# A change to a kernel

A Trainium2 kernel in Tile. Each change is traced through the code before it is run; then its result is given, and at the end why.

## The inputs

From the reference program:

~~~python
D_MODEL = 1024
BATCH = 1
SEQ = 512
DEPTH = 2
EXPAND = 2
MIX_WIDTH = EXPAND * D_MODEL
GMLP_WIDTH = MIX_WIDTH // 2
GMLP_GROUPS = 4
GMLP_GROUP_DIM = GMLP_WIDTH // GMLP_GROUPS
GMLP_CHUNK = 128
ATTN_WIDTH = MIX_WIDTH // 2
HEAD_DIM = 128
N_Q_HEADS = ATTN_WIDTH // HEAD_DIM
N_KV_HEADS = 2
GQA_GROUP = N_Q_HEADS // N_KV_HEADS
KV_WIDTH = N_KV_HEADS * HEAD_DIM
WINDOW = 128
ATTN_BLOCK = 128
HGRN_WIDTH = MIX_WIDTH
HGRN_HEAD_DIM = 128
HGRN_HEADS = HGRN_WIDTH // HGRN_HEAD_DIM
HGRN_CHUNK = 64
EPS = 1e-6
N_EVEN = (DEPTH + 1) // 2
N_ODD = DEPTH // 2
EVEN_SPLITS = [GMLP_WIDTH, GMLP_WIDTH, GMLP_WIDTH, ATTN_WIDTH, KV_WIDTH, KV_WIDTH, ATTN_WIDTH]
ODD_SPLITS = [HGRN_WIDTH] * 5
IN_EVEN = sum(EVEN_SPLITS)
IN_ODD = sum(ODD_SPLITS)
kernel_name = "hybrid_gmlp_swa_hgrn2_encoder"
F32 = jnp.float32
_first_inputs = setup_inputs
_narrow_inputs = setup_inputs
~~~

The reference program's inputs, by name, type and shape:

~~~text
x: float32 [1, 512, 1024]
norm_g_even: float32 [1, 1024]
w_in_even: float32 [1, 1024, 5632]
gmlp_ln_g: float32 [1, 1024]
gmlp_ln_b: float32 [1, 1024]
gmlp_w_s: float32 [1, 4, 128, 128]
gmlp_b_s: float32 [1, 4, 128]
attn_sink: float32 [1, 8]
w_out_even: float32 [1, 2048, 1024]
norm_g_odd: float32 [1, 1024]
w_in_odd: float32 [1, 1024, 10240]
hgrn_gamma_fwd: float32 [2, 2048]
hgrn_gamma_bwd: float32 [2, 2048]
hgrn_head_norm_g: float32 [1, 2048]
w_out_odd: float32 [1, 2048, 1024]
final_norm_g: float32 [1024]
~~~

## The kernel

This version passes the check below. Parts that the changes do not touch are left out, as marked.

~~~python
from collections import deque
from contextlib import ExitStack
import concourse.bass as bass
import concourse.tile as tile
from concourse import mybir
from concourse.bass import ts
from concourse.masks import make_identity
from concourse._compat import with_exitstack
F32 = mybir.dt.float32
F32R = mybir.dt.float32r
BF16 = mybir.dt.bfloat16
I32 = mybir.dt.int32
AF = mybir.ActivationFunctionType
ALU = mybir.AluOpType
AX = mybir.AxisListType
P = 128
S = 512
NT = 4
D = 1024
KT = 8
EPS = 1e-6
HEADS = 16
NQ = 8
SCALE = 128 ** -0.5
FAR = 1e30
SLOT = 8
WARM = 10
class Weights:
    def __init__(self, tc, pool, dma_ahead, split_ahead, raw_bufs, bufs):
        self.tc, self.nc, self.pool = tc, tc.nc, pool
        self.dma_ahead, self.split_ahead = dma_ahead, split_ahead
        self.raw_bufs, self.bufs = raw_bufs, bufs
        self.src, self.raw, self.ready = [], {}, {}
        self.n_dma = self.n_split = self.n_used = 0
        self.halved = 0
    def add(self, ap):
        self.src.append(ap)
    def _dma(self):
        ap = self.src[self.n_dma]
        t = self.pool.tile(list(ap.shape), F32, tag="wraw", name="wraw", bufs=self.raw_bufs)
        if self.n_dma < self.halved:
            for j in range(2):
                self.nc.sync.dma_start(out=t[:, j], in_=ap[:, j])
        else:
            self.nc.sync.dma_start(out=t, in_=ap)
        self.raw[self.n_dma] = t
        self.n_dma += 1
    def _split(self):
        i = self.n_split
        raw = self.raw.pop(i)
        hi = self.pool.tile(list(raw.shape), F32R, tag="whi", name="whi", bufs=self.bufs)
        lo = self.pool.tile(list(raw.shape), F32R, tag="wlo", name="wlo", bufs=self.bufs)
        parts = [slice(0, 1), slice(1, 2)] if i < self.halved else [slice(None)]
        for j in parts:
            self.nc.scalar.copy(hi[:, j], raw[:, j])
            self.nc.vector.tensor_tensor(out=lo[:, j], in0=raw[:, j], in1=hi[:, j].bitcast(F32), op=ALU.subtract)
        self.ready[i] = (hi, lo)
        self.n_split += 1
    def dma(self, n):
        for _ in range(n):
            self._dma()
    def split(self, n):
        for _ in range(n):
            self._split()
    def ahead(self):
        n = len(self.src)
        while self.n_dma < min(n, self.n_used + self.dma_ahead):
            self._dma()
        while self.n_split < min(n, self.n_used + self.split_ahead):
            self._split()
    def take(self):
        self.n_used += 1
        self.ahead()
        return self.ready.pop(self.n_used - 1)
@with_exitstack
def tile_encoder(ctx, tc, x, xT, nge, wie, lng, lnb, ws, bs, sink, woe, ngo, wio, gaf, gab, hng, woo, fng, out):
    nc = tc.nc
    x = x[0]
    out = out[0]
    wie, woe, wio, woo = wie[0], woe[0], wio[0], woo[0]
    cp = ctx.enter_context(tc.tile_pool(name="const", bufs=1))
    wp = ctx.enter_context(tc.tile_pool(name="weights", bufs=1))
    act = ctx.enter_context(tc.tile_pool(name="acts", bufs=1))
    pm = ctx.enter_context(tc.tile_pool(name="pm", bufs=4, space=bass.MemoryType.PSUM))
    pq = ctx.enter_context(tc.tile_pool(name="pq", bufs=4, space=bass.MemoryType.PSUM))
    def mm_bank():
        return pm.tile([P, 512], F32, tag="mm", name="mm")
    def sm_bank():
        return pq.tile([P, 512], F32, tag="sm", name="sm")
    W = Weights(tc, wp, dma_ahead=7, split_ahead=3, raw_bufs=4, bufs=4)
    OU, OV, OZA, OQ, OKV, OZB = 0, 1024, 2048, 3072, 4096, 4608
    def cols(w, c0, n):
        return w[:, c0:c0 + n].rearrange("(k p) n -> p k n", p=P)
    def add_tcols(w, c0):
        W.add(cols(w, c0, P))
    def add_nat(w, c0, n=512):
        kp = 1024 // n
        for j in range(KT // kp):
            W.add(cols(w[kp * j * P:kp * (j + 1) * P], c0, n))
    def add_out(w, k0, nk=4):
        for nh in range(2):
            for j in range(nk // 2):
                r0 = (k0 + 2 * j) * P
                W.add(cols(w[r0:r0 + 2 * P], nh * 512, 512))
    xs = [act.tile([P, D], F32, tag=f"x{t}", name=f"x{t}") for t in range(NT)]
    def load_x(t):
        nc.sync.dma_start(out=xs[t], in_=x[ts(t, P), :])
    small = ctx.enter_context(tc.tile_pool(name="small", bufs=4))
    ident = cp.tile([P, P], F32, tag="ident", name="ident")
    mhalf = cp.tile([P, 4], F32, tag="mhalf", name="mhalf")
    def rstd_of(ss, n, scale, name):
        v = small.tile([P, n], F32, tag=name + "v", name=name + "v")
        nc.vector.tensor_scalar(out=v, in0=ss, scalar1=scale, scalar2=EPS, op0=ALU.mult, op1=ALU.add)
        return inv_sqrt(v, n, name)
    def inv_sqrt(v, n, name):
        r = small.tile([P, n], F32, tag=name + "r", name=name + "r")
        nc.gpsimd.tensor_tensor(out=r, in0=v, in1=mhalf[:, :n], op=ALU.pow)
        return r
    hhi = act.tile([P, KT, S], F32R, tag="hhi", name="hhi")
    hlo = act.tile([P, KT, S], F32R, tag="hlo", name="hlo")
    halves = [slice(0, 512), slice(512, 1024)]
    def square_half(t, nh, ss, scratch):
        nc.scalar.activation(scratch, xs[t][:, halves[nh]], AF.Square, scale=1.0 / 32, accum_out=ss[:, nh:nh + 1])
    def rstd_halves(ss, name):
        v = small.tile([P, 1], F32, tag=name + "v", name=name + "v")
        nc.vector.tensor_scalar(out=v, in0=ss[:, 0:1], scalar1=ss[:, 1:2], scalar2=EPS, op0=ALU.add, op1=ALU.add)
        return inv_sqrt(v, 1, name)
    def norm_to_hT(t, g, h, ss, wait=0):
# ... lines 129 to 131 left out
        if wait:
            yield wait
        for kq in range(2):
            ps = sm_bank()
# ... lines 136 to 143 left out
    side, waiting = [], deque()
    count = [0]
    def tick():
        while waiting and len(side) < 3:
            side.append([waiting.popleft(), 1])
        for job in list(side):
            job[1] -= 1
            if job[1] <= 0:
                try:
                    job[1] = next(job[0])
                except StopIteration:
                    side.remove(job)
    def spawn(gen, delay=1):
        if len(side) < 3:
            side.append([gen, delay])
        else:
            waiting.append(gen)
    def tick_until(cond):
        while not cond():
            assert side or waiting
            tick()
    def mm3(ps, ops):
        n = len(ops)
        for i, (l, r) in enumerate(ops):
            nc.tensor.matmul(ps, lhsT=l, rhs=r, start=(i == 0), stop=(i == n - 1))
            count[0] += 1
            if count[0] % SLOT == 0:
                tick()
    def t_block():
        whi, wlo = W.take()
        ps = mm_bank()
        ops = []
        for k in range(KT):
            ops += [(whi[:, k], hhi[:, k]), (whi[:, k], hlo[:, k]), (wlo[:, k], hhi[:, k])]
        mm3(ps, ops)
        return ps
    def nat_blocks(evac, n=512):
        kp = 1024 // n
        pieces = [W.take() for _ in range(KT // kp)]
        for t in range(NT):
            tick_until(lambda: t in normed)
            ps = mm_bank()
            ops = []
            for k in range(KT):
                whi, wlo = pieces[k // kp]
                a, b = hhi[:, k, ts(t, P)], hlo[:, k, ts(t, P)]
                ops += [(a, whi[:, k % kp]), (a, wlo[:, k % kp]), (b, whi[:, k % kp])]
            mm3(ps[:, :n], ops)
            evac(t, ps)
    def first_block(evac, feed):
        banks = [mm_bank() for _ in range(NT)]
# ... lines 195 to 205 left out
        for t in range(NT):
            evac(t, banks[t])
    def out_blocks(acat, done=None):
        nk = len(acat)
        if done is None:
            order = [(nh, t) for nh in range(2) for t in range(NT)]
        else:
            order = [(nh, t) for t in range(NT) for nh in range(2)]
        pieces = {}
        for nh, t in order:
            if nh not in pieces:
                pieces[nh] = [W.take() for _ in range(nk // 2)]
            ps = mm_bank()
            ops = []
            for k in range(nk):
                ahi, alo = acat[k]
                whi, wlo = pieces[nh][k // 2]
                a, b = ahi[:, ts(t, P)], alo[:, ts(t, P)]
                ops += [(a, whi[:, k % 2]), (a, wlo[:, k % 2]), (b, whi[:, k % 2])]
            mm3(ps, ops)
            xv = xs[t][:, ts(nh, 512)]
            nc.vector.tensor_tensor(out=xv, in0=ps, in1=xv, op=ALU.add)
            if done is not None:
                done(t, nh)
    def act_pair():
        return [act.tile([P, S], F32R, tag=n, name=n, bufs=8) for n in ("ahi", "alo")]
    def split_act(src):
        ahi, alo = act_pair()
        nc.scalar.copy(ahi, src)
        nc.vector.tensor_tensor(out=alo, in0=src, in1=ahi.bitcast(F32), op=ALU.subtract)
        return ahi, alo
    add_nat(wie, OV)
    add_nat(wie, OV + 512)
    for j in range(2):
        add_tcols(wie, OKV + j * P)
    add_nat(wie, OKV + 256, 256)
    plan0 = [("head", h) for h in range(6)] + [("out", 8)] + [("head", 6), ("head", 7), ("gate", 0), ("gate", 1), ("out", 12)]
    plan0 += [("gate", c) for c in range(2, 8)] + [("out", 0), ("out", 4)]
    for kind, i in plan0:
        if kind == "head":
            add_tcols(wie, OQ + i * P)
            add_tcols(wie, OZB + i * P)
        elif kind == "gate":
            add_tcols(wie, OZA + i * P)
            add_tcols(wie, OU + i * P)
        else:
            add_out(woe, i)
    HW = 2048
    OQ1, OF1, OB1, OI1, OZ1 = 0, HW, 2 * HW, 3 * HW, 4 * HW
    for J in range(4):
        add_nat(wio, OI1 + J * 512)
        add_nat(wio, OZ1 + J * 512)
        if J in (1, 2):
            add_out(woo, 4 * (J - 1))
        for h in range(4 * J, 4 * J + 4):
            add_tcols(wio, OQ1 + h * P)
            add_tcols(wio, OF1 + h * P)
            add_tcols(wio, OB1 + h * P)
    add_out(woo, 8, 2)
    add_out(woo, 10, 4)
    add_out(woo, 14, 2)
    with ExitStack() as c0:
        l0 = c0.enter_context(tc.tile_pool(name="l0", bufs=1, reuse_waits="tile"))
        def run(gen):
            for _ in gen:
                pass
        xk = [l0.tile([P, 3, S], F32, tag="pr", name="xk", bufs=2), l0.tile([P, 3, S], F32, tag="pr", name="xk", bufs=2),
              l0.tile([P, 2, S], F32, tag="pThi", name="xk")]
        xk = [xk[k // 3][:, k % 3] for k in range(KT)]
        gcol = l0.tile([P, KT], F32, tag="gcol", name="gcol")
        nc.scalar.dma_start(out=gcol, in_=nge)
        W.halved = 2
        warm = l0.tile([P, S], BF16, tag="mxd", name="warm", bufs=1)
        nc.vector.memset(warm, 0.5)
        wps = sm_bank()
        for _ in range(WARM):
            nc.tensor.matmul(wps, lhsT=warm[:, :P], rhs=warm, start=True, stop=True)
        def load_xk(k):
            nc.sync.dma_start(out=xk[k], in_=xT[k])
        def split_xk(k):
            nc.scalar.activation(hhi[:, k], xk[k], AF.Copy, scale=gcol[:, k:k + 1])
            nc.vector.scalar_tensor_tensor(out=hlo[:, k], in0=xk[k], scalar=gcol[:, k:k + 1],
                                           in1=hhi[:, k].bitcast(F32), op0=ALU.mult, op1=ALU.subtract)
        for j in range(4):
            load_xk(2 * j)
            W.dma(1)
            load_xk(2 * j + 1)
        for t in range(NT):
            load_x(t)
        nc.gpsimd.memset(mhalf, -0.5)
        make_identity(nc, ident)
        def bcast(row, n, tag):
            t = l0.tile([P, n], F32, tag=tag, name=tag)
            nc.sync.dma_start(out=t, in_=row.partition_broadcast(P))
            return t
# ... lines 301 to 305 left out
        wsn = l0.tile([P, 4, P], F32, tag="mxd", name="wsn", bufs=1)
        nc.sync.dma_start(out=wsn, in_=ws[0].rearrange("g t s -> t g s"))
        rq = l0.tile([P, NT], F32, tag="rq", name="rq")
        rq2 = l0.tile([P, NT], F32, tag="rq2", name="rq2")
        rT = l0.tile([P, S], F32, tag="rT", name="rT")
        def token_scales():
            ss = l0.tile([P, NT], F32, tag="ss0", name="ss0")
            junk = l0.tile([P, D], F32, tag="pTlo", name="junk")
# ... lines 314 to 318 left out
            rb = l0.tile([P, NT, P], F32, tag="pTlo", name="rb")
# ... lines 320 to 324 left out
        dist = l0.tile([P, 384], F32, tag="dist", name="dist")
        def prep_dist():
            nc.gpsimd.iota(dist, pattern=[[1, 384]], base=-128, channel_multiplier=-1,
                           allow_small_or_imprecise_dtypes=True)
            ndist = l0.tile([P, 384], F32, tag="mxd", name="ndist")
            nc.vector.tensor_scalar(out=ndist, in0=dist, scalar1=-1.0, scalar2=None, op0=ALU.mult)
            nc.vector.tensor_tensor(out=dist, in0=dist, in1=ndist, op=ALU.max)
            nc.gpsimd.affine_select(out=dist, in_=dist, pattern=[[1, 384]], compare_op=ALU.is_ge,
                                    fill=FAR, base=0, channel_multiplier=-1)
            nc.gpsimd.affine_select(out=dist, in_=dist, pattern=[[-1, 384]], compare_op=ALU.is_ge,
                                    fill=FAR, base=256, channel_multiplier=1)
        wsT = l0.tile([P, 4, P], F32, tag="wsT", name="wsT")
        def prep_ws():
            ps = sm_bank()
            for g in range(4):
                nc.tensor.transpose(ps[:, ts(g, P)], wsn[:, g], ident)
            nc.scalar.copy(wsT.rearrange("p g t -> p (g t)"), ps)
        va = [l0.tile([P, D], F32, tag=f"va{t}", name=f"va{t}") for t in range(NT)]
        st = [l0.tile([P, 2, 6], F32, tag=f"st{t}", name=f"st{t}") for t in range(NT)]
        def layer_norm(t):
            mv = small.tile([P, 2], F32, tag="mv", name="mv")
            nc.vector.bn_aggr(out=mv, in_=st[t])
            v = small.tile([P, 1], F32, tag="lnv", name="lnv")
            nc.vector.tensor_scalar(out=v, in0=mv[:, 1:2], scalar1=rq2[:, t:t + 1], scalar2=EPS, op0=ALU.mult, op1=ALU.add)
            r = inv_sqrt(v, 1, "ln")
            nc.gpsimd.tensor_tensor(out=r, in0=r, in1=rq[:, t:t + 1], op=ALU.mult)
            yield 2
            nc.vector.tensor_scalar(out=va[t], in0=va[t], scalar1=mv[:, 0:1], scalar2=r, op0=ALU.subtract, op1=ALU.mult)
            nc.vector.tensor_tensor(out=va[t], in0=va[t], in1=lngb, op=ALU.mult)
            nc.gpsimd.tensor_tensor(out=va[t], in0=va[t], in1=lnbb, op=ALU.add)
        def evac_va(nh):
            def f(t, ps):
                nc.scalar.copy(va[t][:, ts(nh, 512)], ps)
                nc.vector.bn_stats(out=st[t][:, nh], in_=ps)
                if nh == 1:
                    spawn(layer_norm(t))
            return f
        def feed(j):
            with tc.manual_schedule(engines={mybir.EngineType.Activation, mybir.EngineType.DVE}):
                split_xk(2 * j)
                W.split(1)
                split_xk(2 * j + 1)
# ... lines 367 to 370 left out
        nat_blocks(evac_va(1))
        def split_psum(hi, lo, ps, scale=None):
            if scale is None:
                nc.scalar.copy(hi, ps)
                nc.vector.tensor_tensor(out=lo, in0=ps, in1=hi.bitcast(F32), op=ALU.subtract)
            else:
                nc.scalar.activation(hi, ps, AF.Copy, scale=scale)
                nc.vector.scalar_tensor_tensor(out=lo, in0=ps, scalar=scale, in1=hi.bitcast(F32), op0=ALU.mult, op1=ALU.subtract)
        ps_k = t_block()
        tick_until(lambda: not side and not waiting)
        kThi = l0.tile([P, 2, S], F32R, tag="kThi", name="kThi")
        kTlo = l0.tile([P, 2, S], F32R, tag="lngb", name="kTlo")
        vhi = l0.tile([P, NT, 256], F32R, tag="vhi", name="vhi")
        vlo = l0.tile([P, NT, 256], F32R, tag="lnbb", name="vlo")
        for j in range(2):
            ps = t_block() if j else ps_k
            kt = l0.tile([P, S], F32, tag="zt", name="kt", bufs=2)
# ... lines 388 to 391 left out
        KEYS = {0: (0, 2), 1: (0, 3), 2: (1, 4), 3: (2, 4)}
        def attention(h, qhi, qlo, zs):
            kv = h // 4
            pr = l0.tile([P, NT, 384], F32, tag="pr", name="pr", bufs=2)
            mx = small.tile([P, NT], F32, tag="mx", name="mx")
            bias = l0.tile([P, 384], F32, tag="bias", name="bias")
# ... lines 398 to 417 left out
            nm = small.tile([P, NT], F32, tag="nm", name="nm")
            nc.vector.tensor_scalar(out=nm, in0=mx, scalar1=sinkb[:, h:h + 1], scalar2=-1.0, op0=ALU.max, op1=ALU.mult)
            se = small.tile([P, NT], F32, tag="se", name="se")
            nc.scalar.activation(se, nm, AF.Exp, bias=sinkb[:, h:h + 1])
            sm = small.tile([P, NT], F32, tag="smx", name="smx")
# ... lines 423 to 427 left out
            rd = small.tile([P, NT], F32, tag="rd", name="rd")
# ... lines 429 to 434 left out
            pThi = l0.tile([P, NT, 384], F32R, tag="pThi", name="pThi")
            pTlo = l0.tile([P, NT, 384], F32R, tag="pTlo", name="pTlo")
# ... lines 437 to 455 left out
        def silu_from(ps, pool, tag, bufs, dt=F32):
            z = pool.tile([P, S], F32, tag=tag, name=tag, bufs=bufs)
            zt = pool.tile([P, S], F32, tag="zt", name="zt", bufs=2)
            nc.vector.tensor_tensor(out=zt, in0=ps, in1=rT, op=ALU.mult)
            nc.scalar.activation(z, zt, AF.Sigmoid)
            nc.gpsimd.tensor_tensor(out=z, in0=zt, in1=z, op=ALU.mult)
            return z
        def head(h):
            ps = t_block()
            qhi = l0.tile([P, S], F32R, tag="qhi", name="qhi", bufs=2)
            qlo = l0.tile([P, S], F32R, tag="qlo", name="qlo", bufs=2)
            split_psum(qhi, qlo, ps, SCALE)
            ps = t_block()
            zs = silu_from(ps, l0, "zb", 2)
            spawn(attention(h, qhi, qlo, zs), 2)
        def mixer(c, zs):
            g = c // 2
            ps = sm_bank()
            for n in range(NT):
                nc.tensor.matmul(ps[:, ts(n, P)], lhsT=va[n][:, ts(c, P)], rhs=wsT[:, g], start=True, stop=True)
            mxd = l0.tile([P, NT, P], F32, tag="mxd", name="mxd", bufs=1)
            nc.vector.tensor_tensor(out=mxd, in0=ps.rearrange("p (n t) -> p n t", n=NT),
                                    in1=bsb[:, ts(g, P)].unsqueeze(1).broadcast_to([P, NT, P]), op=ALU.add)
            mv = mxd.rearrange("p n t -> p (n t)")
            nc.gpsimd.tensor_tensor(out=zs, in0=zs, in1=mv, op=ALU.mult)
            acat[c] = split_act(zs)
            yield 1
        def gate(c):
            ps = t_block()
            zs = silu_from(ps, l0, "za", 2)
            ps = t_block()
            nc.gpsimd.tensor_tensor(out=zs, in0=zs, in1=rT, op=ALU.mult)
            nc.vector.tensor_tensor(out=zs, in0=ps, in1=zs, op=ALU.mult)
            spawn(mixer(c, zs), 2)
        def emit_out(i, done=None):
            tick_until(lambda: all(k in acat for k in range(i, i + 4)))
            out_blocks([acat[k] for k in range(i, i + 4)], done)
        for kind, i in plan0[:-1]:
            {"head": head, "gate": gate, "out": emit_out}[kind](i)
        tick_until(lambda: not side and not waiting)
    l1 = ctx.enter_context(tc.tile_pool(name="l1", bufs=1, reuse_waits="tile"))
    rows = l1.tile([80, P], F32, tag="rows", name="rows")
    for d, gsrc in enumerate((gaf, gab)):
        nc.gpsimd.dma_start(out=rows[32 * d:32 * d + 32], in_=gsrc.rearrange("l (h d) -> (l h) d", d=P))
    nc.gpsimd.dma_start(out=rows[64:80], in_=hng[0].rearrange("(h d) -> h d", d=P))
    gm = l1.tile([P, 80], F32, tag="gm", name="gm")
    pt = sm_bank()
    nc.tensor.transpose(pt[:, :80], rows, ident[:80, :80])
    nc.vector.tensor_copy(gm, pt[:, :80])
    hg = gm[:, 64:80]
    gv = gm[:, :64].rearrange("p (d l h) -> p d l h", d=2, l=2)
    mx = l1.tile([P, 2, 1, HEADS], F32, tag="gmx", name="gmx")
    nc.vector.tensor_tensor(out=mx, in0=gv[:, :, 0:1], in1=gv[:, :, 1:2], op=ALU.max)
    nc.vector.tensor_tensor(out=gv, in0=gv, in1=mx.broadcast_to([P, 2, 2, HEADS]), op=ALU.subtract)
    nc.scalar.activation(gm[:, :64], gm[:, :64], AF.Exp)
    nc.vector.tensor_tensor(out=mx, in0=gv[:, :, 0:1], in1=gv[:, :, 1:2], op=ALU.add)
    nc.vector.reciprocal(mx, mx)
    nc.vector.tensor_tensor(out=gv, in0=gv, in1=mx.broadcast_to([P, 2, 2, HEADS]), op=ALU.mult)
    lb = l1.tile([P, 2, 1, HEADS], F32, tag="lb", name="lb")
    oml = l1.tile([P, 2, 1, HEADS], F32, tag="oml", name="oml")
    noml = l1.tile([P, 2, 1, HEADS], F32, tag="noml", name="noml")
    nc.vector.tensor_tensor(out=lb, in0=gv[:, :, 0:1], in1=gv[:, :, 1:2], op=ALU.add)
    nc.vector.tensor_tensor(out=lb, in0=lb, in1=gv[:, :, 0:1], op=ALU.subtract)
    nc.vector.tensor_scalar(out=oml, in0=lb, scalar1=-1.0, scalar2=1.0, op0=ALU.mult, op1=ALU.add)
    nc.vector.tensor_scalar(out=noml, in0=lb, scalar1=1.0, scalar2=-1.0, op0=ALU.mult, op1=ALU.add)
    reset = l1.tile([P, 16, 65], BF16, tag="reset", name="reset")
    nc.gpsimd.memset(reset, 1.0)
    nc.gpsimd.memset(reset[:, :, 0:1], 0.0)
    H = P // 2
    mk = l1.tile([P, P], F32, tag="mk", name="mk")
    mx_ = l1.tile([P, H], F32, tag="mkx", name="mkx")
    nc.gpsimd.memset(mk, 1.0)
    nc.gpsimd.memset(mx_, 1.0)
    for m, w, lo_, sgn, base in ((mk, P, 0, 1, 0), (mk, P, H, -1, H), (mx_, H, 0, -1, 0), (mx_, H, H, 1, 0)):
        v = m[lo_:lo_ + H]
        nc.gpsimd.affine_select(out=v, in_=v, pattern=[[sgn, w]], compare_op=ALU.is_ge, fill=0.0, base=base,
                                channel_multiplier=-sgn)
    mkb = mk.unsqueeze(1).broadcast_to([P, 2, P])
    mxb = mx_.unsqueeze(1).broadcast_to([P, 2, H])
    gain1 = l1.tile([P, D], F32, tag="zv", name="gain1", bufs=2)
    nc.sync.dma_start(out=gain1, in_=ngo[0].partition_broadcast(P))
    g1 = [gain1[:, cs] for cs in halves]
    ht = l1.tile([P, 2, D], F32, tag="iv", name="ht", bufs=2)
    normed.clear()
    sst = {}
    def next_norm(t, nh):
        if nh == 0:
            sst[t] = small.tile([P, 2], F32, tag="ss", name="ss")
        square_half(t, nh, sst[t], ht[:, t % 2, halves[nh]])
        if nh == 1:
            spawn(norm_to_hT(t, g1, ht[:, t % 2], sst[t], 2))
    emit_out(4, next_norm)
    acat1 = {}
    def hgrn(h, sq, sg, iv, zv):
        hl = h % 4
        pause = (7, 1, 1, 1, 1, 4) if h >= 14 else (8, 2, 2, 3, 2, 4)
        hs = ts(hl, P)
        c = l1.tile([P, 2, 8, 65], F32, tag="c", name="c", bufs=2)
        nc.gpsimd.memset(c[:, :, :, 0:1], 0.0)
        for d in range(2):
            nc.scalar.activation(c[:, d, :, 1:65], sg[:, d].rearrange("p (n t) -> p n t", t=64), AF.Ln,
                                 scale=oml[:, d, 0, h:h + 1], bias=lb[:, d, 0, h:h + 1])
        for d in range(2):
            nc.vector.tensor_scalar(out=sg[:, d], in0=sg[:, d], scalar1=noml[:, d, 0, h:h + 1],
                                    scalar2=oml[:, d, 0, h:h + 1], op0=ALU.mult, op1=ALU.add)
        cf = c.rearrange("p d n t -> p (d n t)")
        nc.vector.tensor_tensor_scan(out=cf, data0=reset.rearrange("p n t -> p (n t)"), data1=cf, initial=0.0,
                                     op0=ALU.mult, op1=ALU.add)
        tt = small.tile([P, 2, 8, 1], F32, tag="tt", name="tt", bufs=2)
        nc.vector.tensor_copy(tt, c[:, :, :, 64:65])
        nc.vector.tensor_tensor(out=c[:, :, 0::2], in0=c[:, :, 0::2], in1=tt[:, :, 0::2].broadcast_to([P, 2, 4, 65]),
                                op=ALU.subtract)
        en = l1.tile([P, 2, 8, 65], F32, tag="en", name="en", bufs=1)
        enf = en.rearrange("p d n t -> p (d n t)")
        nc.scalar.activation(enf, cf, AF.Exp, scale=-1.0)
        nc.scalar.activation(cf, cf, AF.Exp)
# ... lines 572 to 582 left out
        asum = l1.tile([P, NT, P], F32, tag="asum", name="asum", bufs=1)
        ax = l1.tile([P, NT, H], F32, tag="ax", name="ax", bufs=1)
# ... lines 585 to 599 left out
        kn = l1.tile([P, 3, 2, P], F32, tag="kn1", name="kn1", bufs=1)
# ... lines 601 to 619 left out
        u = l1.tile([P, 3, 2, P], F32, tag="u", name="u", bufs=1)
# ... lines 621 to 634 left out
        for j in range(3):
            nc.tensor.matmul(po[:, ts(j + 1, P)], lhsT=ck(qf, j + 1), rhs=u[:, j, 0], start=False, stop=False,
                             skip_group_check=True)
            nc.tensor.matmul(po[:, ts(2 - j, P)], lhsT=ck(qb, 2 - j), rhs=u[:, j, 1], start=False, stop=(j == 2),
                             skip_group_check=True)
        yield pause[4]
        o2 = l1.tile([P, NT, P], F32, tag="o2", name="o2", bufs=1)
        pov = po.rearrange("p (n v) -> p n v", n=NT)
        nc.scalar.activation(o2.rearrange("p n v -> p (n v)"), po, AF.Square)
        ss = small.tile([P, NT], F32, tag="hss", name="hss")
        nc.vector.tensor_reduce(out=ss, in_=o2, axis=AX.X, op=ALU.add)
        r = rstd_of(ss, NT, 1.0 / P, "hr")
        nc.vector.tensor_tensor(out=o2, in0=pov, in1=r.unsqueeze(2).broadcast_to([P, NT, P]), op=ALU.mult)
        eng.tensor_tensor(out=o2, in0=o2, in1=zv[:, :, hs], op=ALU.mult)
        yield pause[5]
        ps = sm_bank()
        for n in range(NT):
            nc.tensor.transpose(ps[:, ts(n, P)], o2[:, n], ident)
        ahi, alo = act_pair()
        nc.scalar.activation(ahi, ps, AF.Copy, scale=hg[:, h:h + 1])
        nc.vector.scalar_tensor_tensor(out=alo, in0=ps, scalar=hg[:, h:h + 1], in1=ahi.bitcast(F32),
                                       op0=ALU.mult, op1=ALU.subtract)
        acat1[h] = (ahi, alo)
        yield 1
    for J in range(4):
        iv = l1.tile([P, NT, 512], F32, tag="iv", name="iv", bufs=2)
        zv = l1.tile([P, NT, 512], F32, tag="zv", name="zv", bufs=2)
        def evac_i(t, ps):
            nc.scalar.copy(iv[:, t], ps)
        def evac_z(t, ps):
            nc.scalar.activation(zv[:, t], ps, AF.Sigmoid)
            nc.vector.tensor_tensor(out=zv[:, t], in0=ps, in1=zv[:, t], op=ALU.mult)
        nat_blocks(evac_i)
        nat_blocks(evac_z)
        if J in (1, 2):
            tick_until(lambda: 4 * J - 1 in acat1)
            out_blocks([acat1[4 * (J - 1) + k] for k in range(4)])
        for h in range(4 * J, 4 * J + 4):
            sq = l1.tile([P, 2, S], F32, tag="sq", name="sq", bufs=3)
            sg = l1.tile([P, 2, S], F32, tag="sg", name="sg", bufs=3)
            ps = t_block()
            nc.scalar.activation(sq[:, 0], ps, AF.Sigmoid)
            nc.vector.tensor_tensor(out=sq[:, 0], in0=ps, in1=sq[:, 0], op=ALU.mult)
            for d in range(2):
                ps = t_block()
                nc.scalar.activation(sg[:, d], ps, AF.Sigmoid)
            spawn(hgrn(h, sq, sg, iv, zv))
    gain2 = l1.tile([P, D], F32, tag="iv", name="gain2", bufs=2)
    nc.sync.dma_start(out=gain2, in_=fng.partition_broadcast(P))
    def last_blocks(heads):
        pieces = [W.take() for _ in range(2)]
        junk = l1.tile([P, 512], F32, tag="o2", name="junk", bufs=1)
        xg = [l1.tile([P, 512], F32, tag=tag, name="xg", bufs=1) for tag in ("u", "kn1", "asum", "en")]
        sums, scales = {}, {}
        def part(t, i, c0, n):
            ps = mm_bank()
            ops = []
            nh, cs = c0 // 512, slice(c0 % 512, c0 % 512 + n)
            for k, (ahi, alo) in enumerate(heads):
                whi, wlo = pieces[nh]
                a, b = ahi[:, ts(t, P)], alo[:, ts(t, P)]
                ops += [(a, whi[:, k, cs]), (a, wlo[:, k, cs]), (b, whi[:, k, cs])]
            mm3(ps[:, :n], ops)
            xv = xs[t][:, c0:c0 + n]
            nc.vector.tensor_tensor(out=xv, in0=ps[:, :n], in1=xv, op=ALU.add)
            nc.scalar.activation(junk[:, :n], xv, AF.Square, scale=1.0 / 32, accum_out=sums[t][:, i:i + 1])
        def first_sums(t):
            v = small.tile([P, 1], F32, tag="nrv", name="nrv")
            ss = sums[t]
            nc.vector.tensor_scalar(out=v, in0=ss[:, 0:1], scalar1=ss[:, 1:2], scalar2=EPS, op0=ALU.add, op1=ALU.add)
            return v
        def store(t):
            x0 = xs[t][:, :512]
            nc.vector.scalar_tensor_tensor(out=x0, in0=x0, scalar=scales[t], in1=gain2[:, :512], op0=ALU.mult, op1=ALU.mult)
            nc.sync.dma_start(out=out[ts(t, P), :512], in_=x0)
            nc.scalar.activation(xg[t], xg[t], AF.Copy, scale=scales[t])
            nc.sync.dma_start(out=out[ts(t, P), 512:], in_=xg[t])
        for t in range(NT):
            sums[t] = small.tile([P, 4], F32, tag="ss", name="ss")
            part(t, 0, 0, 512)
            if t:
                scales[t - 1] = inv_sqrt(first_sums(t - 1), 1, "nr")
            part(t, 1, 512, 512 if t < NT - 1 else 256)
            if t < NT - 1:
                nc.gpsimd.tensor_tensor(out=xg[t], in0=xs[t][:, 512:], in1=gain2[:, 512:], op=ALU.mult)
            if t:
                store(t - 1)
        t = NT - 1
        part(t, 2, 768, 256)
        v = first_sums(t)
        x0, x1 = xs[t][:, :512], xs[t][:, 512:]
        nc.vector.tensor_tensor(out=x0, in0=x0, in1=gain2[:, :512], op=ALU.mult)
        nc.vector.tensor_scalar(out=v, in0=sums[t][:, 2:3], scalar1=v, scalar2=None, op0=ALU.add)
        r = inv_sqrt(v, 1, "nr")
        nc.vector.tensor_tensor(out=xg[t][:, :512], in0=x1, in1=gain2[:, 512:], op=ALU.mult)
        nc.scalar.activation(x0, x0, AF.Copy, scale=r)
        nc.vector.tensor_scalar(out=xg[t][:, :512], in0=xg[t][:, :512], scalar1=r, scalar2=None, op0=ALU.mult)
        nc.sync.dma_start(out=out[ts(t, P), 512:], in_=xg[t][:, :512])
        nc.sync.dma_start(out=out[ts(t, P), :512], in_=x0)
    tick_until(lambda: 9 in acat1)
    out_blocks([acat1[8], acat1[9]])
    tick_until(lambda: 13 in acat1)
    out_blocks([acat1[k] for k in range(10, 14)])
    tick_until(lambda: 15 in acat1)
    with tc.manual_schedule(engines={mybir.EngineType.DVE, mybir.EngineType.Activation}):
        last_blocks([acat1[14], acat1[15]])
_INS = ['x', 'xT', 'norm_g_even', 'w_in_even', 'gmlp_ln_g', 'gmlp_ln_b', 'gmlp_w_s', 'gmlp_b_s', 'attn_sink',
        'w_out_even', 'norm_g_odd', 'w_in_odd', 'hgrn_gamma_fwd', 'hgrn_gamma_bwd', 'hgrn_head_norm_g',
        'w_out_odd', 'final_norm_g']
_OUTS = [((1, 512, 1024), 'float32')]
def kernel(**inputs):
# ... lines 746 to 755 left out
    for name in _INS:
        a = _np.ascontiguousarray(given[name])
        arrays[f"in_{name}_dram"] = a
        args.append(nc.dram_tensor(f"in_{name}_dram", a.shape, _mybir.dt.from_np(a.dtype), kind="ExternalInput").ap())
    for i, (shape, dtype) in enumerate(_OUTS):
        dt = _mybir.dt.from_np(_np.dtype(dtype))
        args.append(nc.dram_tensor(f"out_{i}_dram", shape, dt, kind="ExternalOutput").ap())
# ... lines 763 to 768 left out
~~~

## The check

Each version is built for the chip and then run in the instruction-level simulator with its race detector on. The run must end, and the outputs must be finite and agree with the reference within bounds. A version can fail by a data race, a semaphore race, a deadlock, NaN or inf, wrong values, a read of memory that it has not written, or a refusal by the build. The simulator fills memory that was never written with NaN and refuses most reads of bytes that still belong to an earlier tile. Tile gives a tile its slot at its first write; tiles of one tag take their slots in the order in which the code first writes them, while other ready work may be reordered; a deadlock over slots is found when the kernel is built.

## Change 1, to the kernel above

~~~diff
--- before.py
+++ after.py
@@ -24,19 +24,20 @@
 SCALE = 128 ** -0.5
 FAR = 1e30
 SLOT = 8
+PAIRS = 6
 WARM = 10
 class Weights:
     def __init__(self, tc, pool, dma_ahead, split_ahead, raw_bufs, bufs):
         self.tc, self.nc, self.pool = tc, tc.nc, pool
         self.dma_ahead, self.split_ahead = dma_ahead, split_ahead
         self.raw_bufs, self.bufs = raw_bufs, bufs
-        self.src, self.raw, self.ready = [], {}, {}
+        self.src, self.raw, self.ready, self.sums = [], {}, {}, []
         self.n_dma = self.n_split = self.n_used = 0
         self.halved = 0
-    def add(self, ap):
-        self.src.append(ap)
+    def add(self, ap, *more):
+        self.src.append((ap, more))
     def _dma(self):
-        ap = self.src[self.n_dma]
+        ap, more = self.src[self.n_dma]
         t = self.pool.tile(list(ap.shape), F32, tag="wraw", name="wraw", bufs=self.raw_bufs)
         if self.n_dma < self.halved:
             for j in range(2):
@@ -44,6 +45,8 @@
         else:
             self.nc.sync.dma_start(out=t, in_=ap)
         self.raw[self.n_dma] = t
+        if more:
+            self.sums.append((self.n_dma, list(more)))
         self.n_dma += 1
     def _split(self):
         i = self.n_split
@@ -64,7 +67,13 @@
             self._split()
     def ahead(self):
         n = len(self.src)
-        while self.n_dma < min(n, self.n_used + self.dma_ahead):
+        for entry in list(self.sums):
+            i, more = entry
+            if i < self.n_used + self.dma_ahead:
+                self.nc.gpsimd.dma_start(out=self.raw[i], in_=more.pop(0), accum_op=ALU.add)
+                if not more:
+                    self.sums.remove(entry)
+        while self.n_dma < min(n, self.n_used + self.dma_ahead + 1):
             self._dma()
         while self.n_split < min(n, self.n_used + self.split_ahead):
             self._split()
@@ -87,7 +96,7 @@
         return pm.tile([P, 512], F32, tag="mm", name="mm")
     def sm_bank():
         return pq.tile([P, 512], F32, tag="sm", name="sm")
-    W = Weights(tc, wp, dma_ahead=7, split_ahead=3, raw_bufs=4, bufs=4)
+    W = Weights(tc, wp, dma_ahead=7, split_ahead=3, raw_bufs=5, bufs=4)
     OU, OV, OZA, OQ, OKV, OZB = 0, 1024, 2048, 3072, 4096, 4608
     def cols(w, c0, n):
         return w[:, c0:c0 + n].rearrange("(k p) n -> p k n", p=P)
@@ -162,10 +171,10 @@
         while not cond():
             assert side or waiting
             tick()
-    def mm3(ps, ops):
+    def mm3(ps, ops, first=True):
         n = len(ops)
         for i, (l, r) in enumerate(ops):
-            nc.tensor.matmul(ps, lhsT=l, rhs=r, start=(i == 0), stop=(i == n - 1))
+            nc.tensor.matmul(ps, lhsT=l, rhs=r, start=(first and i == 0), stop=(i == n - 1), skip_group_check=not first)
             count[0] += 1
             if count[0] % SLOT == 0:
                 tick()
@@ -228,7 +237,7 @@
             if done is not None:
                 done(t, nh)
     def act_pair():
-        return [act.tile([P, S], F32R, tag=n, name=n, bufs=8) for n in ("ahi", "alo")]
+        return [act.tile([P, S], F32R, tag=n, name=n, bufs=PAIRS) for n in ("ahi", "alo")]
     def split_act(src):
         ahi, alo = act_pair()
         nc.scalar.copy(ahi, src)
@@ -252,17 +261,41 @@
             add_out(woe, i)
     HW = 2048
     OQ1, OF1, OB1, OI1, OZ1 = 0, HW, 2 * HW, 3 * HW, 4 * HW
+    def quarter(j, kh, nh):
+        c0 = (OI1, OZ1)[nh] + j * 512
+        return [cols(wio[(512 * kh + 256 * p):(512 * kh + 256 * p + 256)], c0, 512) for p in range(2)]
+    def add_product(j, name):
+        b11, b12, b21, b22 = quarter(j, 0, 0), quarter(j, 0, 1), quarter(j, 1, 0), quarter(j, 1, 1)
+        terms = {"X1": (b11,), "X2": (b21,), "Z1": (b11, b12), "Z2": (b22,), "Y1": (b11, b12, b22), "Y2": (b12, b22),
+                 "Y3": (b11, b12, b22, b21)}[name]
+        for p in range(2):
+            W.add(*[q[p] for q in terms])
+    plan1 = []
     for J in range(4):
-        add_nat(wio, OI1 + J * 512)
-        add_nat(wio, OZ1 + J * 512)
-        if J in (1, 2):
-            add_out(woo, 4 * (J - 1))
-        for h in range(4 * J, 4 * J + 4):
-            add_tcols(wio, OQ1 + h * P)
-            add_tcols(wio, OF1 + h * P)
-            add_tcols(wio, OB1 + h * P)
-    add_out(woo, 8, 2)
-    add_out(woo, 10, 4)
+        h = 4 * J
+        blocks = [(n, h + i) for i in range(4) for n in "qfb"]
+        if J == 0:
+            plan1 += [("nat", 0)]
+        if J == 3:
+            plan1 += blocks[:6] + [("out", 8 - 4)] + blocks[6:]
+            continue
+        u = [(n, J + 1) for n in ("X1", "X2", "Z1", "Z2", "Y1", "Y2", "Y3")]
+        plan1 += blocks[:6]
+        if J:
+            plan1 += [("out", h - 4)]
+        plan1 += u[:2] + blocks[6:7] + u[2:3] + blocks[7:8] + u[3:4] + blocks[8:9] + u[4:5] + blocks[9:10] + u[5:6] + blocks[10:] + u[6:]
+    for kind, i in plan1:
+        if kind == "nat":
+            add_nat(wio, OI1)
+            add_nat(wio, OZ1)
+        elif kind in "qfb":
+            add_tcols(wio, (OQ1, OF1, OB1)["qfb".index(kind)] + i * P)
+        elif kind == "out":
+            add_out(woo, i)
+        else:
+            add_product(i, kind)
+    add_out(woo, 8, 4)
+    add_out(woo, 12, 2)
     add_out(woo, 14, 2)
     with ExitStack() as c0:
         l0 = c0.enter_context(tc.tile_pool(name="l0", bufs=1, reuse_waits="tile"))
@@ -274,6 +307,9 @@
         xk = [xk[k // 3][:, k % 3] for k in range(KT)]
         gcol = l0.tile([P, KT], F32, tag="gcol", name="gcol")
         nc.scalar.dma_start(out=gcol, in_=nge)
+        early = small.tile([P, 1], F32, tag="early", name="early")
+        nc.gpsimd.memset(early, 0.0)
+        nc.scalar.activation(early, early, AF.Copy)
         W.halved = 2
         warm = l0.tile([P, S], BF16, tag="mxd", name="warm", bufs=1)
         nc.vector.memset(warm, 0.5)
@@ -351,6 +387,7 @@
             yield 2
             nc.vector.tensor_scalar(out=va[t], in0=va[t], scalar1=mv[:, 0:1], scalar2=r, op0=ALU.subtract, op1=ALU.mult)
             nc.vector.tensor_tensor(out=va[t], in0=va[t], in1=lngb, op=ALU.mult)
+            yield 2
             nc.gpsimd.tensor_tensor(out=va[t], in0=va[t], in1=lnbb, op=ALU.add)
         def evac_va(nh):
             def f(t, ps):
@@ -496,8 +533,8 @@
     l1 = ctx.enter_context(tc.tile_pool(name="l1", bufs=1, reuse_waits="tile"))
     rows = l1.tile([80, P], F32, tag="rows", name="rows")
     for d, gsrc in enumerate((gaf, gab)):
-        nc.gpsimd.dma_start(out=rows[32 * d:32 * d + 32], in_=gsrc.rearrange("l (h d) -> (l h) d", d=P))
-    nc.gpsimd.dma_start(out=rows[64:80], in_=hng[0].rearrange("(h d) -> h d", d=P))
+        nc.sync.dma_start(out=rows[32 * d:32 * d + 32], in_=gsrc.rearrange("l (h d) -> (l h) d", d=P))
+    nc.sync.dma_start(out=rows[64:80], in_=hng[0].rearrange("(h d) -> h d", d=P))
     gm = l1.tile([P, 80], F32, tag="gm", name="gm")
     pt = sm_bank()
     nc.tensor.transpose(pt[:, :80], rows, ident[:80, :80])
@@ -548,7 +585,7 @@
     acat1 = {}
     def hgrn(h, sq, sg, iv, zv):
         hl = h % 4
-        pause = (7, 1, 1, 1, 1, 4) if h >= 14 else (8, 2, 2, 3, 2, 4)
+        pause = (7, 1, 1, 2, 1, 4) if h >= 14 else (8, 2, 2, 4, 2, 4)
         hs = ts(hl, P)
         c = l1.tile([P, 2, 8, 65], F32, tag="c", name="c", bufs=2)
         nc.gpsimd.memset(c[:, :, :, 0:1], 0.0)
@@ -656,29 +693,137 @@
                                        op0=ALU.mult, op1=ALU.subtract)
         acat1[h] = (ahi, alo)
         yield 1
-    for J in range(4):
-        iv = l1.tile([P, NT, 512], F32, tag="iv", name="iv", bufs=2)
-        zv = l1.tile([P, NT, 512], F32, tag="zv", name="zv", bufs=2)
+    spill = ctx.enter_context(tc.tile_pool(name="spill", bufs=1, space=bass.MemoryType.DRAM))
+    kept = {(i, p): spill.tile([P, 2, 4, P], F32, name=f"form{i}{p}", tag=f"form{i}{p}") for i in range(1, 5) for p in range(2)}
+    formed = set()
+    def quarter_of_h(a, th, kh, p):
+        return a[:, 4 * kh:4 * kh + 4, ts(2 * th + p, P)]
+    def form_tile():
+        return l1.tile([P, 2, 4, P], F32R, tag="form", name="form", bufs=2)
+    def make_forms(p):
+        hi, lo = hhi.bitcast(F32), hlo.bitcast(F32)
+        q = lambda th, kh: (quarter_of_h(hi, th, kh, p), quarter_of_h(lo, th, kh, p))
+        a11, a12, a21, a22 = q(0, 0), q(0, 1), q(1, 0), q(1, 1)
+        s1, s2 = (l1.tile([P, 4, P], F32, tag="zv", name="s", bufs=2)[:] for _ in range(2))
+        def op(out, a, b, o):
+            nc.vector.tensor_tensor(out=out, in0=a, in1=b, op=o)
+        def keep(i, s):
+            f = form_tile()
+            nc.scalar.copy(f[:, 0], s)
+            op(f[:, 1], s, f[:, 0].bitcast(F32), ALU.subtract)
+            nc.sync.dma_start(out=kept[i, p], in_=f.bitcast(F32))
+        op(s1, a21[0], a22[0], ALU.subtract)
+        op(s2, a21[1], a22[1], ALU.subtract)
+        op(s1, s1, s2, ALU.add)
+        yield 1
+        keep(1, s1)
+        yield 1
+        op(s2, s1, a11[0], ALU.subtract)
+        op(s2, s2, a11[1], ALU.subtract)
+        yield 1
+        keep(2, s2)
+        yield 1
+        op(s2, s2, a12[0], ALU.add)
+        op(s2, s2, a12[1], ALU.add)
+        yield 1
+        keep(4, s2)
+        yield 1
+        op(s1, a11[0], a21[0], ALU.subtract)
+        op(s2, a11[1], a21[1], ALU.subtract)
+        op(s1, s1, s2, ALU.add)
+        yield 1
+        keep(3, s1)
+        formed.add(p)
+        yield 1
+    def load_form(i, p):
+        f = form_tile()
+        nc.sync.dma_start(out=f.bitcast(F32), in_=kept[i, p])
+        return f
+    def sub(out, a, b):
+        nc.vector.tensor_tensor(out=out, in0=a, in1=b, op=ALU.subtract)
+    ivs, zvs, banks, loaded = {}, {}, {}, {}
+    def silu(zv, t):
+        sig = l1.tile([P, 512], F32, tag="o2", name="sig", bufs=1)
+        nc.scalar.activation(sig, zv[:, t], AF.Sigmoid)
+        nc.gpsimd.tensor_tensor(out=zv[:, t], in0=zv[:, t], in1=sig, op=ALU.mult)
+    FORM_OF = {"Z1": 1, "Z2": 4, "Y1": 2, "Y2": 3}
+    NEXT = {"X2": "Z1", "Z1": "Z2", "Z2": "Y1", "Y1": "Y2"}
+    def product(j, name):
+        if name == "X1":
+            ivs[j] = l1.tile([P, NT, 512], F32, tag="iv", name="iv", bufs=2)
+        if name == "Z1":
+            zvs[j] = l1.tile([P, NT, 512], F32, tag="zv", name="zv", bufs=2)
+        iv, zv = ivs[j], zvs.get(j)
+        pieces = [W.take() for _ in range(2)]
+        first = name[1] == "1"
+        for p in range(2):
+            if first:
+                banks[name[0], p] = mm_bank()
+            ps = banks[name[0], p]
+            if name in FORM_OF:
+                f = loaded.pop((name, p))
+                a_of = lambda k: (f[:, 0, k], f[:, 1, k])
+            else:
+                th, kh = {"X1": (0, 0), "X2": (0, 1), "Y3": (1, 1)}[name]
+                a_of = lambda k: [quarter_of_h(a, th, kh, p)[:, k] for a in (hhi, hlo)]
+            ops = []
+            for k in range(4):
+                (a, b), (whi, wlo) = a_of(k), pieces[k // 2]
+                ops += [(a, whi[:, k % 2]), (a, wlo[:, k % 2]), (b, whi[:, k % 2])]
+            mm3(ps, ops, first)
+            if name in NEXT:
+                loaded[NEXT[name], p] = load_form(FORM_OF[NEXT[name]], p)
+            if name == "X1":
+                nc.scalar.copy(iv[:, 2 + p], ps)
+            elif name == "X2":
+                nc.scalar.copy(iv[:, p], ps)
+            elif name == "Z1":
+                sub(zv[:, 2 + p], ps, iv[:, 2 + p])
+            elif name == "Z2":
+                sub(zv[:, p], ps, iv[:, 2 + p])
+            elif name == "Y1":
+                sub(zv[:, p], zv[:, p], ps)
+                silu(zv, p)
+            elif name == "Y2":
+                sub(zv[:, 2 + p], zv[:, 2 + p], ps)
+                silu(zv, 2 + p)
+            else:
+                nc.vector.tensor_tensor(out=iv[:, 2 + p], in0=ps, in1=iv[:, 2 + p], op=ALU.add)
+    def first_group():
+        iv = ivs[0] = l1.tile([P, NT, 512], F32, tag="iv", name="iv", bufs=2)
+        zv = zvs[0] = l1.tile([P, NT, 512], F32, tag="zv", name="zv", bufs=2)
         def evac_i(t, ps):
             nc.scalar.copy(iv[:, t], ps)
         def evac_z(t, ps):
             nc.scalar.activation(zv[:, t], ps, AF.Sigmoid)
             nc.vector.tensor_tensor(out=zv[:, t], in0=ps, in1=zv[:, t], op=ALU.mult)
         nat_blocks(evac_i)
+        for p in range(2):
+            spawn(make_forms(p), 2)
         nat_blocks(evac_z)
-        if J in (1, 2):
-            tick_until(lambda: 4 * J - 1 in acat1)
-            out_blocks([acat1[4 * (J - 1) + k] for k in range(4)])
-        for h in range(4 * J, 4 * J + 4):
-            sq = l1.tile([P, 2, S], F32, tag="sq", name="sq", bufs=3)
-            sg = l1.tile([P, 2, S], F32, tag="sg", name="sg", bufs=3)
+    cur = {}
+    for kind, i in plan1:
+        if kind == "nat":
+            first_group()
+        elif kind == "q":
+            cur["sq"] = l1.tile([P, 2, S], F32, tag="sq", name="sq", bufs=3)
+            cur["sg"] = l1.tile([P, 2, S], F32, tag="sg", name="sg", bufs=3)
+            sq = cur["sq"]
             ps = t_block()
             nc.scalar.activation(sq[:, 0], ps, AF.Sigmoid)
             nc.vector.tensor_tensor(out=sq[:, 0], in0=ps, in1=sq[:, 0], op=ALU.mult)
-            for d in range(2):
-                ps = t_block()
-                nc.scalar.activation(sg[:, d], ps, AF.Sigmoid)
-            spawn(hgrn(h, sq, sg, iv, zv))
+        elif kind in "fb":
+            ps = t_block()
+            nc.scalar.activation(cur["sg"][:, "fb".index(kind)], ps, AF.Sigmoid)
+            if kind == "b":
+                spawn(hgrn(i, cur["sq"], cur["sg"], ivs[i // 4], zvs[i // 4]))
+        elif kind == "out":
+            tick_until(lambda: i + 3 in acat1)
+            out_blocks([acat1[i + k] for k in range(4)])
+        else:
+            if (kind, i) == ("X1", 1):
+                tick_until(lambda: len(formed) == 2)
+            product(i, kind)
     gain2 = l1.tile([P, D], F32, tag="iv", name="gain2", bufs=2)
     nc.sync.dma_start(out=gain2, in_=fng.partition_broadcast(P))
     def last_blocks(heads):
@@ -731,10 +876,10 @@
         nc.vector.tensor_scalar(out=xg[t][:, :512], in0=xg[t][:, :512], scalar1=r, scalar2=None, op0=ALU.mult)
         nc.sync.dma_start(out=out[ts(t, P), 512:], in_=xg[t][:, :512])
         nc.sync.dma_start(out=out[ts(t, P), :512], in_=x0)
-    tick_until(lambda: 9 in acat1)
-    out_blocks([acat1[8], acat1[9]])
+    tick_until(lambda: 11 in acat1)
+    out_blocks([acat1[k] for k in range(8, 12)])
     tick_until(lambda: 13 in acat1)
-    out_blocks([acat1[k] for k in range(10, 14)])
+    out_blocks([acat1[12], acat1[13]])
     tick_until(lambda: 15 in acat1)
     with tc.manual_schedule(engines={mybir.EngineType.DVE, mybir.EngineType.Activation}):
         last_blocks([acat1[14], acat1[15]])
~~~

### Trace

1. The hunks in order.
 - `Weights`: `src` holds `(ap, more)`. `sums` queues accumulating gpsimd DMAs onto `wraw`. DMA runs one further ahead, and `raw_bufs` goes 4 to 5.
 - `mm3` gains `first`, which feeds `start` and `skip_group_check`.
 - `act_pair`: tags `ahi`/`alo` go from 8 slots to 6.
 - The `wio`/`woo` weight order becomes `plan1`, with seven products per group.
 - `early`: a [P,1] memset and a scalar copy.
 - `layer_norm` gets one more `yield 2`.
 - The `rows` loads move from gpsimd to sync, and `pause` changes.
 - A DRAM pool `spill`, tag `form` (2 slots), and `make_forms`, whose tiles `s1`, `s2` use tag `zv` (2 slots).
 - `product`, `first_group` and the `plan1` loop replace the J loop.
 - The tail runs outputs over heads 8..11, then 12..13, then 14..15.

2. `Weights.ahead`. With `n_used = u`, DMAs run to index u+7, and sums are issued only for i < u+7. An entry with four operands (Y3) has `more` of length 3, and one addition goes out per `ahead` call. An entry loaded at i = u+7 gets its additions at u+1, u+2 and u+3. Its split comes once i < u'+3, that is u' = u+5. All three precede the split, and `self.raw[i]` is still present until `_split` pops it. The skill page on DMA says accumulation belongs to GpSimd (SWDGE) and that each accumulate must wait for the earlier DMA's semaphore. All of these are accesses to one tile, whose write dependencies Tile tracks. Nothing is lost here.

3. Space in bytes. Acts and weights before: 16+16+16+32+16+16+16 = 128 KiB. After: 16+16+16+24+20+16+16 = 124 KiB. The printed l0 tags (pr 12, va 16, pThi 6, pTlo 6 and the rest) come to about 87 KiB, so the passing version already held about 215 KiB plus small tiles. The printed l1 tags come to about 83.3 KiB, plus `form` 8 KiB, giving 91.3, which makes 215.3 KiB. The two totals are nearly equal. Unprinted parts of `token_scales` and `hgrn` may hold more tags, so the total cannot be closed to the last KiB, and no fault is claimed from it.

4. `ahi`/`alo` with six slots in layer 0. After `("out", 12)`, pairs 0 and 1 are live and gates 2..7 follow before `("out", 0)`. Mixer 6 is spawned with delay 2, and gate 7 runs 48 matmuls, which is six ticks. Its `split_act` is therefore written in the code before out 0, as the seventh live pair. Does that lock up? Out 0 reads pairs 0..3, which are written, and uses `mm` banks and weights, none of which depend on pair 6. Other ready work may pass the blocked copy, so out 0 frees four slots. This closes.

5. `plan1`, run by hand.
 - J = 0: nat, heads 0 and 1, then products for j = 1 among the blocks of heads 2 and 3.
 - J = 1: h = 4, heads 4 and 5, then `("out", h - 4)` = out 0.
 - J = 2: h = 8, heads 8 and 9, then out 4.
 - J = 3: `plan1 += blocks[:6] + [("out", 8 - 4)] + blocks[6:]`, which is out 4 a second time.

 `out_blocks` does `in0=ps, in1=xv, op=ALU.add` into `xs`, so heads 4..7 would be added to the residual twice. `add_out(woo, 4)` is also queued twice, so the weights line up and nothing masks the duplicate. The tail covers 8..11, 12..13 and 14..15 once each. Numerically, this alone would give finite wrong values. The second reading also keeps pairs 4..7 live past J = 2.

6. Product algebra, briefly. X1 writes `iv[:, 2 + p]` as A11·B11. X2 accumulates A12·B21 with `first=False` in the same bank. The read in between is ordered by the bank dependency, `mm3` ends X1 with `stop=True`, and the skill page on PSUM says that hardware allows a synchronised read in the middle of a group. Bits set by X1 stay set, so X2 adds. Banks X, Z and Y are held across blocks: X until X2, then Z and Y similarly, at most two plus the current ones in four `mm` slots. No cycle shows here.

7. `make_forms` and tag `zv`. `first_group` runs `nat_blocks(evac_i)`, then spawns `make_forms(0)` and `make_forms(1)`, each with delay 2, then `nat_blocks(evac_z)`. By then all four norms have been reached through `t in normed`. If `side` has room for both, they advance on the same ticks.
 - Tick T: p = 0 writes `s1`, `s2`; then p = 1 writes its own `s1`, `s2`.
 - T+1: `keep(1, s1)` for p = 0, then for p = 1.
 - T+2: the `op(s2, ...)` pairs.
 - T+3: `keep(2, s2)` for p = 0, then for p = 1.

 Part of `norm_to_hT` is left out. A leftover job would only shift the second generator by a few ticks. The first yields seven or more times at one tick each, so they would still interleave.

8. Slots for that order. Tag `zv` has `bufs=2`. `gain1` occupies one until the norms end. Then s1(0) and s2(0) take both. s1(1) needs s1(0) or s2(0) released. s1(0) lives until `keep(3, s1)`. s2(0) is last read by the final `op(s1, s1, s2, ALU.add)`, after `keep(4, s2)`. So s1(1) waits on the p = 0 chain through keep 2 and keep 4.

9. Can the p = 0 chain run ahead while s1(1) waits? Its arithmetic on DVE may pass the blocked write. Its `keep` calls, however, take tag `form`, first-written in code order: f(1,0), f(1,1), f(2,0), f(2,1). So f(2,0) may not receive its slot before f(1,1). f(1,1) is first written by `nc.scalar.copy(f[:, 0], s)` from s1(1), which has no slot. s2(0) cannot be released, nor overwritten by the following `op(s2, s2, a12[0], ...)`, before f(2,0) has read it. The cycle is f(2,0) → f(1,1) → s1(1) → release of s2(0) → f(2,0). The free second `form` slot does not help, because order, not count, holds it. `zvs[0]`, first written by `evac_z`, queues on the same tag, so PE would stop too once the `mm` banks fill.

10. Remaining places. `early` is written by the memset before the copy. `rows` on sync changes only the queue, and the transpose still depends on it. The `kept` DRAM tiles are written by `keep` before `load_form`, and `tick_until(lambda: len(formed) == 2)` puts the writes first in the code. `sig` shares the `o2` tag with one slot and is released at the gpsimd multiply. No other fault.

11. Weighing. The cycle of step 9 follows from two-slot `zv` and interleaved first writes of `form`. It would be found when the kernel is built, before anything runs. The doubled out 4 of step 5 is certain numerically, but shows only if the build succeeds. The forecast is a deadlock over slots, with wrong values behind it.

Verdict before the run: it deadlocks (chance of passing: 3 in 100).

### Result

The version deadlocked.

~~~text
DeadlockException: Deadlock detected!
Tile c_4332 (needed by I-4333, InstMemset from kernel.py::591) is waiting for a slot of tag 'c' (without tag= or offset=, a tile's tag is its name) of pool 'l1' (bufs=2); all of that tag's slots are held by c_3754, c_3915.
Tile s_3496 (needed by I-3498, InstTensorTensor from kernel.py::709) is waiting for a slot of tag 'zv' of pool 'l1' (bufs=2); all of that tag's slots are held by s_3491, s_3492.
Tile mm_3646 (needed by I-3647, InstMatmult from kernel.py::177) is waiting for a slot of tag 'mm' (without tag= or offset=, a tile's tag is its name) of pool 'pm' (bufs=4); all of that tag's slots are held by mm_3474, mm_3519, mm_3562, mm_3611.
Tile whi_3675 (needed by I-3677, InstTensorCopy from kernel.py::58) is waiting for a slot of tag 'whi' (without tag= or offset=, a tile's tag is its name) of pool 'weights' (bufs=4); all of that tag's slots are held by whi_3458, whi_3464, whi_3470, whi_3642.
Tile wraw_3673 (needed by I-3674, InstDMACopy from kernel.py::46) is waiting for a slot of tag 'wraw' (without tag= or offset=, a tile's tag is its name) of pool 'weights' (bufs=5); all of that tag's slots are held by wraw_3450, wraw_3456, wraw_3462, wraw_3468, wraw_3640.
If the tiles on a line above must be live at the same time, raise bufs= for their tag or give some of them another tag.
  line 908, in kernel: with _tile.TileContext(nc) as tc:
~~~

## Trying a fix

Step 9 found it: s_3491 and s_3492 hold both `zv` slots and s_3496 waits; mm_3646, whi_3675, wraw_3673 and c_4332 queue behind. One 8 KiB `zv` tile must hold all four scratch areas, leaving a slot for `zvs[0]`. Step 5's repeated out 4 goes too.

~~~diff
--- before.py
+++ after.py
@@ -278,5 +278,5 @@
             plan1 += [("nat", 0)]
         if J == 3:
-            plan1 += blocks[:6] + [("out", 8 - 4)] + blocks[6:]
+            plan1 += blocks
             continue
         u = [(n, J + 1) for n in ("X1", "X2", "Z1", "Z2", "Y1", "Y2", "Y3")]
@@ -701,9 +701,9 @@
     def form_tile():
         return l1.tile([P, 2, 4, P], F32R, tag="form", name="form", bufs=2)
-    def make_forms(p):
+    def make_forms(p, scratch):
         hi, lo = hhi.bitcast(F32), hlo.bitcast(F32)
         q = lambda th, kh: (quarter_of_h(hi, th, kh, p), quarter_of_h(lo, th, kh, p))
         a11, a12, a21, a22 = q(0, 0), q(0, 1), q(1, 0), q(1, 1)
-        s1, s2 = (l1.tile([P, 4, P], F32, tag="zv", name="s", bufs=2)[:] for _ in range(2))
+        s1, s2 = (scratch[:, 2 * p + i] for i in range(2))
         def op(out, a, b, o):
             nc.vector.tensor_tensor(out=out, in0=a, in1=b, op=o)
@@ -799,6 +799,7 @@
             nc.vector.tensor_tensor(out=zv[:, t], in0=ps, in1=zv[:, t], op=ALU.mult)
         nat_blocks(evac_i)
+        scratch = l1.tile([P, 4, 4, P], F32, tag="zv", name="scratch", bufs=2)
         for p in range(2):
-            spawn(make_forms(p), 2)
+            spawn(make_forms(p, scratch), 2)
         nat_blocks(evac_z)
     cur = {}
~~~

Both generators write disjoint quarters of one tile, so no `form` write waits on a second scratch slot. `zvs[0]` follows `gain1`, and `zvs[1]` follows the scratch. Four areas of 2 KiB equal the existing slot size. Without the repeated out 4, each head is added once. The remaining risk is left-out `hgrn` lines, the SBUF total, or an untested part of the products; a pass is likelier than not. Chance of passing: 77 in 100.

The patched version passed the check.

The patched version passed in the check and was not run on a chip. For the check the patch cures the fault and keeps both chains interleaved, but all scratch stays held until both end. "must hold" is too strong: idle tags such as `u` and `kn1` have slots of 3 KiB, and each could hold one of the 2 KiB areas. The removal of the second out 4 was not tested alone.

## Why change 1 failed

The rule is the check's: one tag's tiles are first written in code order, and a tile keeps its slot until its last use. Where the slots do not cover all holders at once, a later holder waits for an earlier one. That is a deadlock only if the earlier one in turn waits for the later one before its release, as the first-write order of `form` makes it do here. Before the change, `zv` held only `gain1` and one `zv` tile per group, and neither waited for a further `zv` slot before its own release.

On a chip. The build stops while the instructions are being ordered, so no program exists and nothing reaches a chip.

The trace in hindsight. The forecast of a deadlock was right. Steps 8 and 9 decided it and hold. Step 7 could not see all of `norm_to_hT`; the ids settle that the second generator started directly after the first one's opening three ops. The message lists no `form` wait, which fits step 9's remark that order, not count, holds it, but does not prove that edge. Step 3 left space open; the patched version's pass closes that question for its own tiles. The second fault of step 5, heads 4..7 added twice, was never run by itself; the patched version lacks it, having `plan1 += blocks`.

To carry over. When a change spawns two generators that each hold several tiles of one tag, write out their ticks and check whether the tag's slots cover both at once. If they do not, check whether anything, such as a second tag's first-write order, makes the generator that holds the slots wait for the one without any. If nothing does and one generator already holds every slot it needs, the second generator only waits.
